# A change to a kernel

A Trainium2 kernel in Tile for eight cores. Each change is traced through the code before it is run; then its result is given, and at the end why.

## The inputs

From the reference program:

~~~python
D_MODEL = 1024
BATCH = 1
SEQ = 256
DEPTH = 2
GRID_W = 64
HEAD_DIM = 64
RMS_EPS = 1e-6
NEG_INF = -1e30
Q_BLOCK = 128
A_HEADS = 4
NA_ROWS_MAX = 8
NA_COLS = 16
B_HEADS = 4
DILATED_BRANCHES = ((128, 1), (512, 4), (2048, 16))
C_HEADS = 8
C_KV_HEADS = 2
ROPE_THETA = 10000.0
A_W = A_HEADS * HEAD_DIM
B_W = B_HEADS * HEAD_DIM
C_W = C_HEADS * HEAD_DIM
C_KV_W = C_KV_HEADS * HEAD_DIM
MIX_W = A_W + B_W + C_W
IN_SPLITS = (A_W, A_W, A_W, B_W, B_W, B_W, C_W, C_KV_W, C_KV_W)
IN_COLS = sum(IN_SPLITS)
N_GROUPS = 4
EXPERTS_PER_GROUP = 8
N_EXPERTS = N_GROUPS * EXPERTS_PER_GROUP
TOP_K_IN_GROUP = 2
D_EXPERT = 512
MOE_BLOCK = 256
kernel_name = "hybrid_na_dilated_gqa_hiermoe_encoder"
_drawn_inputs = setup_float32
def setup_float32(seed: int = 0) -> dict:
    key = jax.random.key(0)
    ks = jax.random.split(key, 16)
    f32 = jnp.float32
    nrm = jax.random.normal
    return {
        "x": nrm(ks[0], (BATCH, SEQ, D_MODEL), f32),
        "norm1_g": 1.0 + 0.05 * nrm(ks[1], (DEPTH, D_MODEL), f32),
        "w_in": nrm(ks[2], (DEPTH, D_MODEL, IN_COLS), f32) * D_MODEL ** -0.5,
        "qk_norm_g": 1.0 + 0.05 * nrm(ks[3], (DEPTH, 3, 2, HEAD_DIM), f32),
        "na_rpb": 0.1 * nrm(ks[4], (DEPTH, A_HEADS, 2 * NA_ROWS_MAX - 1, 2 * NA_COLS - 1), f32),
        "mix_norm_g": 1.0 + 0.05 * nrm(ks[5], (DEPTH, MIX_W), f32),
        "w_out": nrm(ks[6], (DEPTH, MIX_W, D_MODEL), f32) * MIX_W ** -0.5,
        "norm2_g": 1.0 + 0.05 * nrm(ks[7], (DEPTH, D_MODEL), f32),
        "w_router_group": nrm(ks[8], (DEPTH, D_MODEL, N_GROUPS), f32) * D_MODEL ** -0.5,
        "b_router_group": 0.01 * nrm(ks[9], (DEPTH, N_GROUPS), f32),
        "w_router_expert": nrm(ks[10], (DEPTH, D_MODEL, N_EXPERTS), f32) * D_MODEL ** -0.5,
        "b_router_expert": 0.01 * nrm(ks[11], (DEPTH, N_EXPERTS), f32),
        "w_gate": nrm(ks[12], (DEPTH, N_EXPERTS, D_MODEL, D_EXPERT), f32) * D_MODEL ** -0.5,
        "w_up": nrm(ks[13], (DEPTH, N_EXPERTS, D_MODEL, D_EXPERT), f32) * D_MODEL ** -0.5,
        "w_down": nrm(ks[14], (DEPTH, N_EXPERTS, D_EXPERT, D_MODEL), f32) * D_EXPERT ** -0.5,
    }
def setup_float32(seed=0):
    import zlib
    import numpy as np
    out = dict(_drawn_inputs(seed))
    spreads = {}
    factors = {'b_router_group': 5.938, 'b_router_expert': 3.823}
    for name, (base, spread) in spreads.items():
        noise = np.random.default_rng([zlib.crc32(name.encode()), seed]).standard_normal(out[name].shape)
        drawn = base * np.exp(spread * noise) if base else spread * noise
        out[name] = jnp.asarray(drawn.astype(out[name].dtype))
    for name, factor in factors.items():
        out[name] = (out[name] * factor).astype(out[name].dtype)
    return out
def setup_inputs():
    return {k: jnp.asarray(v).astype(jnp.bfloat16) for k, v in setup_float32(0).items()}
~~~

## The kernel

This version passes the check below. Parts that the changes do not touch are left out, as marked.

~~~python
import math
import ml_dtypes
import numpy as np
import concourse.bass as bass
import concourse.tile as tile
from concourse import mybir
BF = mybir.dt.bfloat16
F32 = mybir.dt.float32
ALU = mybir.AluOpType
ACT = mybir.ActivationFunctionType
X = mybir.AxisListType.X
ALLC = ("core_a", "core_b", "hbm")
GROUPS = [list(range(8))]
EPS = 1e-6
CAP = 128
def input_shard_spec():
    return {
        "x": (None, ALLC, None),
        "w_gate": (None, ALLC, None, None),
        "w_up": (None, ALLC, None, None),
        "w_down": (None, ALLC, None, None),
    }
def _tok(R, j, t):
    return 32 * R + 2 * t + j
def _const_f32():
    p = np.arange(128)
    cols = {}
# ... lines 28 to 46 left out
    off, out = {}, []
    o = 0
    for k, v in cols.items():
        off[k] = (o, v.shape[1])
        o += v.shape[1]
        out.append(np.broadcast_to(v, (128, v.shape[1])))
    return np.concatenate(out, 1).astype(np.float32), off
def _const_bf():
    p = np.arange(128)
    cols = {}
# ... lines 57 to 64 left out
    off, out = {}, []
    o = 0
    for k, v in cols.items():
        off[k] = (o, v.shape[1])
# ... lines 69 to 71 left out
def _bias_tables():
# ... lines 73 to 75 left out
    for core in range(8):
        for j in range(2):
# ... lines 78 to 84 left out
            else:
                h = core - 4
                slope = 2.0 ** (-8.0 * (h + 1) / 4)
                d = np.abs(q[:, None] - keys[None])
                cnt = (d <= 64).astype(int) + ((d % 4 == 0) & (d <= 256)) + ((d % 16 == 0) & (d <= 1024))
                b = np.where(cnt > 0, -slope * d + np.log(np.maximum(cnt, 1)), -1e30)
            b = np.where(b < -1e29, b, b * 8.0)
            hi = b.astype(ml_dtypes.bfloat16).astype(np.float64)
            lo = np.where(b < -1e29, 0.0, b - hi)
            tabs[core, :, 0, j * 256:(j + 1) * 256] = hi
            tabs[core, :, 1, j * 256:(j + 1) * 256] = lo
    flip = np.zeros((2, 128, 128), np.float32)
    for r in range(4):
        for u in range(32):
            flip[0, 32 * r + 31 - u, 32 * r + u] = 8.0
    return tabs.astype(ml_dtypes.bfloat16), flip.astype(ml_dtypes.bfloat16)
def kernel(tc, ins, outs):
    nc = tc.nc
# ... lines 103 to 106 left out
    cf_d = nc.inline_tensor(cf_np, name="cf_tab")
    cb_d = nc.inline_tensor(cb_np, name="cb_tab")
    tab_d = nc.inline_tensor(tab_np, name="bias_tab")
    flip_d = nc.inline_tensor(flip_np, name="flip_tab")
    pid = nc.sync.partition_id()
    pida = nc.scalar.partition_id()
    import contextlib
    with contextlib.ExitStack() as ctx:
        const = ctx.enter_context(tc.sbuf_pool(name="const", bufs=1))
        wexp = ctx.enter_context(tc.sbuf_pool(name="wexp", bufs=5))
        wattn = ctx.enter_context(tc.sbuf_pool(name="wattn", bufs=1))
        ex = ctx.enter_context(tc.sbuf_pool(name="ex", bufs=1))
        sb = ctx.enter_context(tc.sbuf_pool(name="sb", bufs=1))
        sm = ctx.enter_context(tc.sbuf_pool(name="sm", bufs=2))
# ... lines 121 to 123 left out
        gub = [psg.tile([128, 2, 2, 128], F32, name=f"gub{i}") for i in range(2)]
        for g in gub:
            nc.vector.memset(g[:], 0.0)
        def mmt(shape, dt=F32, name="mmt"):
            return psm.tile(shape, dt, tag="mm", name=name)
        def tt(shape, dt=F32, name="tt"):
            return pst.tile(shape, dt, tag="t", name=name)
        cf = const.tile([128, cf_np.shape[1]], F32, name="cf")
        cb = const.tile([128, cb_np.shape[1]], BF, name="cb")
        def CF(k):
            o, n = cf_off[k]
            return cf[:, o:o + n]
        def CB(k):
            o, n = cb_off[k]
            return cb[:, o:o + n]
        xin = const.tile([128, 256], BF, name="xin")
        for c in range(4):
            (nc.sync, nc.scalar)[c % 2].dma_start(
                out=xin[32 * c:32 * c + 32, :],
                in_=ins["x"][0, :, c * 256:(c + 1) * 256].rearrange("(t j) f -> j t f", j=2))
        gn_in = const.tile([128, 4, 256], BF, name="gn_in")
        nc.sync.dma_start(out=cf[:], in_=cf_d[:])
        nc.scalar.dma_start(out=cb[:], in_=cb_d[:])
        for i, nm in ((0, "norm1_g"), (2, "norm2_g"), (1, "norm1_g"), (3, "norm2_g")):
            nc.scalar.dma_start(
                out=gn_in[:, i, :],
                in_=ins[nm][i % 2, :].rearrange("(c f) -> c f", c=4).unsqueeze(1).broadcast_to([4, 32, 256]))
        tab = const.tile([128, 2, 512], BF, name="tab")
        flip = const.tile([128, 128], BF, name="flip")
        bulk_q = []
        depth = 4
        def bulk(out, in_):
            i = nc.sync.dma_start(out=out, in_=in_)
            if len(bulk_q) >= depth:
                tc.add_manual_dep(i.ins, bulk_q[-depth].ins.name,
                                  mybir.DependencyInfo(mybir.DependencyClass.Sync, mybir.DependencyReason.DATA), reason="pace")
            bulk_q.append(i)
        win_t, wout_t, mixg_t, gqk_t, rpbP_t, wr_t, rb_t = [], [], [], [], [], [], []
        def load_attn_weights(l):
            win = wattn.tile([128, 8, 384], BF, name="win", bufs=1)
            w = ins["w_in"][l].rearrange("(k p) n -> p k n", p=128)
            ab = (pid // 4) * 768 + (pid % 4) * 64
            starts = [ab, pid * 64 + 1536, ab + 256, (pid // 4) * 64 + 2048, ab + 512, (pid // 4) * 64 + 2176]
            for i, s in enumerate(starts):
                bulk(win[:, :, 64 * i:64 * i + 64], w[:, :, bass.ds(s, 64)])
            win_t.append(win)
        def load_small(l):
            gq = wattn.tile([128, 4, 64], BF, name="gq", bufs=2)
            qk = ins["qk_norm_g"]
            src = qk[l, bass.ds(pida // 4, 1), :, :]
            nc.scalar.dma_start(out=gq[:, 0:4:2, :], in_=src.broadcast_to([128, 2, 64]))
            nc.scalar.dma_start(out=gq[:, 1:4:2, :], in_=qk[l, 2:3, :, :].broadcast_to([128, 2, 64]))
            gqk_t.append(gq)
            rp = wattn.tile([128, 2, 256], BF, name="rp", bufs=1)
            for j in range(2):
                for r in range(4):
                    off = l * 1860 + (pida % 4) * 465 + ((7 - r) * 31 + 15 - j - 62)
                    a = bass.AP(tensor=ins["na_rpb"], offset=off, ap=[[2, 32], [31, 4], [1, 64]])
                    nc.scalar.dma_start(out=rp[32 * r:32 * r + 32, j, :].rearrange("p (a b) -> p a b", a=4), in_=a)
            rpbP_t.append(rp)
            mg = wattn.tile([128, 8], BF, name="mg", bufs=2)
            for s in range(2):
                nc.scalar.dma_start(out=mg[64 * s:64 * s + 64, :],
                                    in_=ins["mix_norm_g"][l, 512 * s:512 * s + 512].rearrange("(r d) -> d r", d=64))
            mixg_t.append(mg)
            wrb = wattn.tile([128, 8, 36], BF, name="wrb", bufs=1)
            nc.scalar.dma_start(out=wrb[:, :, 0:4], in_=ins["w_router_group"][l].rearrange("(k p) n -> p k n", p=128))
            nc.scalar.dma_start(out=wrb[:, :, 4:36], in_=ins["w_router_expert"][l].rearrange("(k p) n -> p k n", p=128))
            wr = wattn.tile([128, 8, 36], F32, name="wr", bufs=2)
            nc.gpsimd.tensor_copy(wr[:], wrb[:])
            wr_t.append(wr)
            rbb = wattn.tile([32, 36], BF, name="rbb", bufs=1)
            nc.scalar.dma_start(out=rbb[:, 0:4], in_=ins["b_router_group"][l:l + 1, :].broadcast_to([32, 4]))
            nc.scalar.dma_start(out=rbb[:, 4:36], in_=ins["b_router_expert"][l:l + 1, :].broadcast_to([32, 32]))
            rb_t.append(rbb)
        def load_wout(l):
            wo = wattn.tile([128, 8, 1024], BF, name="wo", bufs=1)
            for s in range(2):
                for hh in range(4):
                    bulk(wo[64 * s:64 * s + 64, 2 * hh:2 * hh + 2, :],
                         ins["w_out"][l, 512 * s + 128 * hh:512 * s + 128 * hh + 128, :].rearrange("(r d) n -> d r n", d=64))
            wout_t.append(wo)
        wts = []
        def load_experts(l):
            res = []
            for e in range(4):
                wg = wexp.tile([128, 8, 512], BF, name="wg")
                wu = wexp.tile([128, 8, 512], BF, name="wu", bufs=4)
                wd = wexp.tile([128, 4, 1024], BF, name="wd", bufs=4)
                for src, dst in ((ins["w_gate"], wg), (ins["w_up"], wu), (ins["w_down"], wd)):
                    kk = dst.shape[1]
                    v = src[l, e].rearrange("(k p) n -> p k n", p=128)
                    for hh in range(4):
                        ks = slice(hh * kk // 4, (hh + 1) * kk // 4)
                        bulk(dst[:, ks, :], v[:, ks, :])
                res.append((wg, wu, wd))
            wts.append(res)
        load_attn_weights(0)
        nc.scalar.dma_start(out=tab[:], in_=tab_d[bass.ds(pida, 1)].rearrange("o p a b -> (o p) a b"))
        nc.scalar.dma_start(out=flip[:], in_=flip_d[bass.ds(pida // 4, 1)].rearrange("o p a -> (o p) a"))
        load_small(0)
        load_wout(0)
        load_experts(0)
        load_attn_weights(1)
        load_small(1)
        load_wout(1)
        load_experts(1)
        eps_t = const.tile([128, 1], F32, name="eps_t")
        nc.vector.memset(eps_t[:], EPS)
        eps64 = const.tile([128, 1], F32, name="eps64")
        nc.vector.memset(eps64[:], EPS)
        hTall = [ex.tile([128, 8, 256], BF, name="hTall")] * 2
        orc = [ex.tile([128, 2, 128], BF, name=f"orc{l}") for l in range(2)]
        h2all = [ex.tile([128, 8, 256], BF, name="h2all")] * 2
        wrc = [ex.tile([128, 2, 4], F32, name=f"wrc{l}") for l in range(2)]
        yrc = [ex.tile([128, 2, 1024], BF, name="yrc")] * 2
        oall = hTall[0]
        lgp = ex.tile([32, 8], F32, name="lgp")
        nc.vector.memset(lgp[:], -3e38)
        shared = [hTall[0], *orc, h2all[0], *wrc, yrc[0]]
        nc.scalar.preload_act_table_set("natural_log_exp_and_others")
        xf = sb.tile([128, 256], F32, name="xf", bufs=2)
        nc.vector.tensor_copy(xf[:], xin[:])
        with tc.collective(replica_groups=GROUPS, shared_outs=[t[:] for t in shared], sems=11) as cc:
            sems = cc.sems
            def rms_scale(x):
                sq = sm.tile([128, 256], F32, name="sq", tag="s1k", bufs=3)
                ss = sm.tile([128, 1], F32, name="ss")
                nc.scalar.activation(sq[:], x[:], ACT.Square, accum_out=ss[:])
                ps = tt([128, 1], name="ps_ss")
                nc.tensor.matmul(ps[:], lhsT=CF("b4"), rhs=ss[:], start=True, stop=True)
                ln = sm.tile([128, 1], F32, name="ln")
                nc.scalar.activation(ln[:], ps[:], ACT.Ln, bias=eps_t[:])
                r = sm.tile([128, 1], F32, name="r")
                nc.scalar.activation(r[:], ln[:], ACT.Exp, scale=-0.5)
                return r
            for l in range(2):
                S = sems[5 * l:5 * l + 5]
                r1 = rms_scale(xf)
                h = sm.tile([128, 256], BF, name="h")
# ... lines 264 to 267 left out
                hTo = sb.tile([128, 256], BF, name="hTo")
                nc.vector.tensor_copy(hTo[:], pt[:].rearrange("p a b -> p (a b)"))
                cc.remote_dma_broadcast_einops(hTall[l][:], hTo[:], remote_sem=S[0], repeat="R p f -> S p R f")
                cc.wait_inc(S[0], 16, acquire=[hTall[l][:]])
                gq = gqk_t[l]
                gcos = sb.tile([128, 2, 2, 64], F32, name="gcos")
                gsin = sb.tile([128, 2, 2, 64], F32, name="gsin")
                gC8 = gq[:, 1:4:2, :]
                for j in range(2):
                    for qk in range(2):
                        nc.gpsimd.tensor_tensor(gcos[:, j, qk, :], gC8[:, qk, :], CF("cos")[:, 64 * j:64 * j + 64], ALU.mult)
                        gv = gC8[:, qk, :].rearrange("p (a s f) -> p a s f", a=2, s=2)
                        sv = CF("sin")[:, 64 * j:64 * j + 64].rearrange("p (a s f) -> p a s f", a=2, s=2)
                        ov = gsin[:, j, qk, :].rearrange("p (a s f) -> p a s f", a=2, s=2)
                        for s in range(2):
                            nc.gpsimd.tensor_tensor(ov[:, :, s, :], gv[:, :, 1 - s, :], sv[:, :, s, :], ALU.mult)
                hTr = sb.tile([128, 2, 8, 8, 16], BF, name="hTr", tag="A4")
                hsrc = hTall[l][:].rearrange("p r (k j t) -> p j k r t", k=8, j=2)
                nc.vector.tensor_copy(hTr[:, 0], hsrc[:, 0])
                nc.scalar.copy(hTr[:, 1], hsrc[:, 1])
                qkT = sb.tile([128, 2, 2, 128], BF, name="qkT")
                V = sb.tile([128, 2, 128], BF, name="V")
                for j in range(2):
# ... lines 291 to 295 left out
                    sq = sm.tile([128, 4, 64], F32, name="sqp", tag="s1k", bufs=3)
                    nc.scalar.activation(sq[:].rearrange("p a b -> p (a b)"), pp[:, 0:256], ACT.Square)
                    ss4 = sm.tile([128, 4], F32, name="ss4")
                    nc.vector.tensor_reduce(ss4[:], sq[:], X, ALU.add)
                    ln4 = sm.tile([128, 4], F32, name="ln4")
                    nc.scalar.activation(ln4[:], ss4[:], ACT.Ln, bias=eps64[:], scale=1.0 / 64)
                    r4 = sm.tile([128, 4], F32, name="r4")
                    nc.scalar.activation(r4[:], ln4[:], ACT.Exp, scale=-0.5, bias=0.0)
                    ppv = pp[:, 0:256].rearrange("p (q s d) -> p q s d", q=2, s=2)
                    un = sm.tile([128, 2, 2, 64], F32, name="un", tag="s1k", bufs=3)
                    nc.vector.tensor_tensor(un[:, :, 0, :], ppv[:, :, 0, :], gq[:, 0:4:2, :], ALU.mult)
                    ca = sm.tile([128, 2, 64], F32, name="ca")
                    nc.vector.tensor_tensor(ca[:], ppv[:, :, 1, :], gcos[:, j], ALU.mult)
                    cs = sm.tile([128, 2, 64], F32, name="cs")
                    for s in range(2):
# ... lines 311 to 315 left out
                    qk = sm.tile([128, 4, 64], BF, name="qk")
# ... lines 317 to 327 left out
                for s in range(2):
                    for j in range(2):
                        nc.tensor.matmul(scs[s][:, 256 * j:256 * j + 256], lhsT=qkT[64 * s:64 * s + 64, 0, j, :],
                                         rhs=kT[64 * s:64 * s + 64], start=(s == 1), stop=(s == 1))
                    if s == 0:
                        nc.tensor.matmul(scs[0][:], lhsT=CB("ident"), rhs=tab[:, 1, :], start=False, stop=True)
                mx = sm.tile([128, 4], F32, name="mx")
                nm = sm.tile([128, 4], F32, name="nm")
                lsum = sm.tile([128, 4], F32, name="lsum")
                PP = sb.tile([128, 2, 4, 256], BF, name="PP", tag="B4")
                P = PP[:, 0]
                for s in range(2):
                    nc.vector.tensor_reduce(mx[:, 2 * s:2 * s + 2], scs[s][:].rearrange("p (a b) -> p a b", a=2), X, ALU.max)
                    nc.vector.tensor_scalar(nm[:, 2 * s:2 * s + 2], mx[:, 2 * s:2 * s + 2], -0.125, None, ALU.mult)
                    for j in range(2):
                        i = 2 * s + j
                        nc.scalar.activation(P[:, i, :], scs[s][:, 256 * j:256 * j + 256], ACT.Exp, bias=nm[:, i:i + 1],
                                             scale=0.125, accum_out=lsum[:, i:i + 1])
                rl = sm.tile([128, 4], F32, name="rl")
                nc.vector.reciprocal(rl[:], lsum[:])
                PT = PP[:, 1].rearrange("p a (b c) -> p a b c", b=2)
                op = mmt([128, 2, 128], name="op")
# ... lines 350 to 364 left out
                O = sb.tile([128, 2, 128], BF, name="O")
# ... lines 366 to 370 left out
                osq = sm.tile([128, 2, 2, 64], F32, name="osq", tag="s1k", bufs=3)
                orv = orc[l][:].rearrange("p j (s d) -> p j s d", s=2)
                nc.vector.tensor_tensor(osq[:], orv, orv, ALU.mult)
                oss = sm.tile([128, 2, 2], F32, name="oss")
                nc.vector.tensor_reduce(oss[:].rearrange("p s j -> p j s"), osq[:], X, ALU.add)
                pg = tt([128, 4], name="pg")
                nc.tensor.matmul(pg[:, 0:2], lhsT=CF("gab"), rhs=oss[:, 0, :], start=True, stop=True)
                nc.tensor.matmul(pg[:, 2:4], lhsT=CF("gc"), rhs=oss[:, 1, :], start=True, stop=True)
                lng = sm.tile([128, 4], F32, name="lng")
                nc.scalar.activation(lng[:], pg[:], ACT.Ln, bias=eps_t[:])
                rg = sm.tile([128, 2, 2], F32, name="rg")
                nc.scalar.activation(rg[:].rearrange("p s j -> p (s j)"), lng[:], ACT.Exp, scale=-0.5)
                On = sb.tile([128, 2, 128], BF, name="On")
                nc.vector.tensor_tensor(On[:].rearrange("p j (s d) -> p j s d", s=2), orv,
                                        rg[:].rearrange("p s j -> p j s").unsqueeze(3).broadcast_to([128, 2, 2, 64]), ALU.mult)
                po = tt([128, 2, 128], BF, name="po")
                for j in range(2):
                    nc.tensor.transpose(po[:, j, :], On[:, j, :], CB("ident"))
                OT = sb.tile([128, 8, 2, 16], BF, name="OT")
                nc.vector.tensor_tensor(OT[:].rearrange("p r j t -> p j r t"),
# ... lines 391 to 398 left out
                x1 = sb.tile([128, 256], F32, name="x1")
                nc.vector.tensor_tensor(x1[:], xo[:], xf[:], ALU.add)
                r2 = rms_scale(x1)
                h2f = sb.tile([128, 256], F32, name="h2f")
                nc.vector.scalar_tensor_tensor(h2f[:], x1[:], r2[:], gn_in[:, 2 + l, :], ALU.mult, ALU.mult)
                h2b = sb.tile([128, 256], BF, name="h2b")
# ... lines 405 to 408 left out
                for b in range(2):
                    nc.tensor.transpose(phf[:, 128 * b:128 * b + 128], h2f[:, 128 * b:128 * b + 128], CF("identf"))
                hTf = sb.tile([128, 256], F32, name="hTf")
                nc.scalar.copy(hTf[:], phf[:])
                pl = tt([32, 36], name="pl")
                for b in range(2):
                    for c in range(4):
                        nc.tensor.matmul(pl[:], lhsT=hTf[:, 128 * b + 32 * c:128 * b + 32 * c + 32], rhs=wr_t[l][:, 2 * c + b, :],
                                         start=(b == 0 and c == 0), stop=(b == 1 and c == 3))
                lg = sm.tile([32, 32], F32, name="lg")
                nc.vector.tensor_tensor(lgp[:, 0:4], pl[:, 0:4], rb_t[l][:, 0:4], ALU.add)
                nc.vector.tensor_tensor(lg[:], pl[:, 4:36], rb_t[l][:, 4:36], ALU.add)
                g8v = sm.tile([32, 8], F32, name="g8v")
                g8i = sm.tile([32, 8], mybir.dt.uint32, name="g8i")
                nc.vector.max(g8v[:], lgp[:])
                nc.vector.max_index(g8i[:], g8v[:], lgp[:])
                gi = sm.tile([32, 1], F32, name="gi")
                nc.vector.tensor_copy(gi[:], g8i[:, 0:1])
                pen = sm.tile([32, 4], F32, name="pen")
                nc.vector.tensor_scalar(pen[:], CF("iota")[0:32, 0:4], gi[:], -1e30, ALU.not_equal, ALU.mult)
                em = sm.tile([32, 4, 8], F32, name="em")
                nc.vector.tensor_tensor(em[:], lg[:].rearrange("p (a b) -> p a b", a=4),
                                        pen[:].unsqueeze(2).broadcast_to([32, 4, 8]), ALU.add)
                ngm = sm.tile([32, 1], F32, name="ngm")
                nc.vector.tensor_scalar(ngm[:], g8v[:, 0:1], -1.0, None, ALU.mult)
                gex = sm.tile([32, 4], F32, name="gex")
                gsum = sm.tile([32, 1], F32, name="gsum")
                nc.scalar.activation(gex[:], lgp[:, 0:4], ACT.Exp, bias=ngm[:], accum_out=gsum[:])
                emf = em[:].rearrange("p a b -> p (a b)")
                e8v = sm.tile([32, 8], F32, name="e8v")
                e8i = sm.tile([32, 8], mybir.dt.uint32, name="e8i")
                nc.vector.max(e8v[:], emf)
                nc.vector.max_index(e8i[:], e8v[:], emf)
                dl = sm.tile([32, 1], F32, name="dl")
                nc.vector.tensor_tensor(dl[:], e8v[:, 1:2], e8v[:, 0:1], ALU.subtract)
                ed = sm.tile([32, 1], F32, name="ed")
                nc.scalar.activation(ed[:], dl[:], ACT.Exp)
                ei = sm.tile([32, 2], F32, name="ei")
                nc.vector.tensor_copy(ei[:], e8i[:, 0:2])
                den = sm.tile([32, 1], F32, name="den")
                nc.vector.scalar_tensor_tensor(den[:], ed[:], 1.0, gsum[:], ALU.add, ALU.mult)
                ww = sm.tile([32, 2], F32, name="ww")
                nc.vector.reciprocal(ww[:, 0:1], den[:])
                nc.vector.tensor_tensor(ww[:, 1:2], ww[:, 0:1], ed[:], ALU.mult)
                W1 = sm.tile([32, 32], F32, name="W1")
                W2 = sm.tile([32, 32], F32, name="W2")
                nc.vector.tensor_scalar(W1[:], CF("iota")[0:32, 0:32], ei[:, 0:1], ww[:, 0:1], ALU.is_equal, ALU.mult)
                nc.vector.tensor_scalar(W2[:], CF("iota")[0:32, 0:32], ei[:, 1:2], ww[:, 1:2], ALU.is_equal, ALU.mult)
                Wo = sm.tile([32, 32], F32, name="Wo")
                nc.vector.tensor_tensor(Wo[:], W1[:], W2[:], ALU.add)
                cc.remote_dma_broadcast_einops(wrc[l][:], Wo[:], remote_sem=S[3],
                                               rearrange="R (j t) (S e) -> S (R t) j e", sizes={"t": 16, "e": 4})
                cc.wait_inc(S[2], 16, acquire=[h2all[l][:]])
                cc.wait_inc(S[3], 16, acquire=[wrc[l][:]])
                nc.scalar.preload_act_table_set("silu_and_others")
                M = sm.tile([128, 2, 4], BF, name="M")
                nc.vector.tensor_scalar(M[:], wrc[l][:], 0.0, None, ALU.is_gt)
                M0 = sm.tile([128, 8], BF, name="M0")
                nc.vector.memset(M0[:, 0:4], 0.0)
                nc.vector.tensor_copy(M0[:, 4:8], M[:, 0, :])
                pr = tt([128, 2, 4], name="pr")
                nc.tensor.matmul(pr[:].rearrange("p a b -> p (a b)"), lhsT=CB("ones"), rhs=M0[:], start=True, stop=False)
                nc.tensor.matmul(pr[:].rearrange("p a b -> p (a b)"), lhsT=CB("tri"), rhs=M[:].rearrange("p a b -> p (a b)"), start=False, stop=True)
                rk = sm.tile([128, 2, 4], F32, name="rk")
                nc.vector.scalar_tensor_tensor(rk[:], pr[:], 1.0, M[:], ALU.add, ALU.mult)
                nc.vector.tensor_scalar(rk[:], rk[:], -1.0, None, ALU.add)
                G = sb.tile([128, 2, 4, 128], BF, name="G")
                GW = sb.tile([128, 2, 4, 128], BF, name="GW")
                iob = CF("iota").unsqueeze(1).broadcast_to([128, 2, 128])
                for hf in range(2):
                    for j in range(2):
                        es = slice(2 * hf, 2 * hf + 2)
                        nc.vector.tensor_tensor(G[:, j, es], iob, rk[:, j, es].unsqueeze(2).broadcast_to([128, 2, 128]), ALU.is_equal)
                xg = [sb.tile([128, 8, 128], BF, name=f"xg{e}") for e in range(4)]
                for e in range(4):
                    for h2 in range(2):
                        pgx = mmt([128, 4, 128], name="pgx")
                        for k4 in range(4):
                            kt = 4 * h2 + k4
                            for j in range(2):
                                nc.tensor.matmul(pgx[:, k4, :], lhsT=h2all[l][:, 2 * (kt // 2) + j, 128 * (kt % 2):128 * (kt % 2) + 128],
                                                 rhs=G[:, j, e], start=(j == 0), stop=(j == 1))
                        if h2 == 0:
                            nc.vector.tensor_copy(xg[e][:, 0:4, :], pgx[:])
                        else:
                            nc.scalar.copy(xg[e][:, 4:8, :], pgx[:])
                for j in range(2):
                    nc.gpsimd.tensor_tensor(GW[:, j], G[:, j], wrc[l][:, j, :].unsqueeze(2).broadcast_to([128, 4, 128]), ALU.mult)
                Sc = sb.tile([128, 4, 2, 128], BF, name="Sc")
# ... lines 498 to 504 left out
                for e in range(4):
                    wg, wu, wd = wts[l][e]
                    hh = sm.tile([128, 4, 128], BF, name="hh")
                    for half in range(2):
                        pgu = gub[half]
                        for gi_, wt in enumerate((wg, wu)):
                            for f2 in range(2):
                                ft = 2 * half + f2
                                for k in range(8):
                                    nc.tensor.matmul(pgu[:, gi_, f2, :], lhsT=wt[:, k, 128 * ft:128 * ft + 128],
                                                     rhs=xg[e][:, k, :], start=(k == 0), stop=(k == 7))
                        sg = sm.tile([128, 2, 128], F32, name="sg", tag="s1k", bufs=3)
                        nc.scalar.activation(sg[:], pgu[:, 0], ACT.Silu)
                        nc.vector.tensor_tensor(hh[:, 2 * half:2 * half + 2, :], sg[:], pgu[:, 1], ALU.mult)
                    yb = sm.tile([128, 2, 512], BF, name="yb")
                    pys = [tt([128, 512], name=f"py{n}") for n in range(2)]
                    for n in range(2):
                        for ft in range(4):
# ... lines 523 to 529 left out
                yT = sb.tile([128, 2, 1024], BF, name="yT", tag="B4")
                for j in range(2):
                    nc.vector.tensor_copy(yT[:, j, 0:512], ys[2 * j][:])
                    nc.scalar.copy(yT[:, j, 512:1024], ys[2 * j + 1][:])
                cc.remote_dma_broadcast_einops(yrc[l][:], yT[:], remote_sem=S[4], rearrange="R (S t) j f -> S (R t) j f")
                cc.wait_inc(S[4], 16, acquire=[yrc[l][:]])
                nc.scalar.preload_act_table_set("natural_log_exp_and_others")
# ... lines 537 to 541 left out
                if l == 0:
                    xf = sb.tile([128, 256], F32, name="xf", bufs=2)
                    nc.vector.tensor_tensor(xf[:], px[:], x1[:], ALU.add)
                else:
                    ob = sb.tile([128, 256], BF, name="ob")
# ... lines 547 to 555 left out
~~~

## The check

Each version is built for the chip and then run in the instruction-level simulator with its race detector on. The run must end, and the outputs must be finite and agree with the reference within bounds. A version can fail by a data race, a semaphore race, a deadlock, NaN or inf, wrong values, a read of memory that it has not written, or a refusal by the build. The simulator fills memory that was never written with NaN and refuses most reads of bytes that still belong to an earlier tile. Tile gives a tile its slot at its first write; tiles of one tag take their slots in the order in which the code first writes them, while other ready work may be reordered; a deadlock over slots is found when the kernel is built. The race detector takes semaphore waits and drains, with what follows from them, as order. Queue order serves between TensorE's matmuls and transposes, except in the row-tile case below; on another engine it does not order a compute instruction's write after an earlier compute instruction's read, whatever the distance. It also counts as data races, when nothing orders them, two engines on one PSUM bank and 32-partition quadrant, reads included; two matmuls from different row tiles of one tiling mode into one bank and quadrant; and two Pool instructions in which different Q7 cores both read or both write the same 16 partitions, the cores being counted from each operand's start partition. A wait on an engine's compute instruction covers its earlier compute instructions. Most reads of SBUF or PSUM bytes last written under another tensor's name are refused, padding included.

## Change 1, to the kernel above

~~~diff
--- before.py
+++ after.py
@@ -88,7 +88,6 @@
                 d = np.abs(q[:, None] - keys[None])
                 cnt = (d <= 64).astype(int) + ((d % 4 == 0) & (d <= 256)) + ((d % 16 == 0) & (d <= 1024))
                 b = np.where(cnt > 0, -slope * d + np.log(np.maximum(cnt, 1)), -1e30)
-            b = np.where(b < -1e29, b, b * 8.0)
             hi = b.astype(ml_dtypes.bfloat16).astype(np.float64)
             lo = np.where(b < -1e29, 0.0, b - hi)
             tabs[core, :, 0, j * 256:(j + 1) * 256] = hi
@@ -96,7 +95,7 @@
     flip = np.zeros((2, 128, 128), np.float32)
     for r in range(4):
         for u in range(32):
-            flip[0, 32 * r + 31 - u, 32 * r + u] = 8.0
+            flip[0, 32 * r + 31 - u, 32 * r + u] = 1.0
     return tabs.astype(ml_dtypes.bfloat16), flip.astype(ml_dtypes.bfloat16)
 def kernel(tc, ins, outs):
     nc = tc.nc
@@ -109,7 +108,6 @@
     tab_d = nc.inline_tensor(tab_np, name="bias_tab")
     flip_d = nc.inline_tensor(flip_np, name="flip_tab")
     pid = nc.sync.partition_id()
-    pida = nc.scalar.partition_id()
     import contextlib
     with contextlib.ExitStack() as ctx:
         const = ctx.enter_context(tc.sbuf_pool(name="const", bufs=1))
@@ -138,16 +136,19 @@
             return cb[:, o:o + n]
         xin = const.tile([128, 256], BF, name="xin")
         for c in range(4):
-            (nc.sync, nc.scalar)[c % 2].dma_start(
+            nc.sync.dma_start(
                 out=xin[32 * c:32 * c + 32, :],
                 in_=ins["x"][0, :, c * 256:(c + 1) * 256].rearrange("(t j) f -> j t f", j=2))
         gn_in = const.tile([128, 4, 256], BF, name="gn_in")
+        small_q = []
+        def small(out, in_):
+            small_q.append((out, in_))
+        def ld_gn(l):
+            for i, nm in ((0, "norm1_g"), (2, "norm2_g")):
+                small(gn_in[:, i + l, :], ins[nm][l, :].rearrange("(c f) -> c f", c=4).unsqueeze(1).broadcast_to([4, 32, 256]))
         nc.sync.dma_start(out=cf[:], in_=cf_d[:])
-        nc.scalar.dma_start(out=cb[:], in_=cb_d[:])
-        for i, nm in ((0, "norm1_g"), (2, "norm2_g"), (1, "norm1_g"), (3, "norm2_g")):
-            nc.scalar.dma_start(
-                out=gn_in[:, i, :],
-                in_=ins[nm][i % 2, :].rearrange("(c f) -> c f", c=4).unsqueeze(1).broadcast_to([4, 32, 256]))
+        nc.sync.dma_start(out=cb[:], in_=cb_d[:])
+        ld_gn(0)
         tab = const.tile([128, 2, 512], BF, name="tab")
         flip = const.tile([128, 128], BF, name="flip")
         bulk_q = []
@@ -158,6 +159,9 @@
                 tc.add_manual_dep(i.ins, bulk_q[-depth].ins.name,
                                   mybir.DependencyInfo(mybir.DependencyClass.Sync, mybir.DependencyReason.DATA), reason="pace")
             bulk_q.append(i)
+            if small_q:
+                o, i_ = small_q.pop(0)
+                nc.sync.dma_start(out=o, in_=i_)
         win_t, wout_t, mixg_t, gqk_t, rpbP_t, wr_t, rb_t = [], [], [], [], [], [], []
         def load_attn_weights(l):
             win = wattn.tile([128, 8, 384], BF, name="win", bufs=1)
@@ -170,31 +174,29 @@
         def load_small(l):
             gq = wattn.tile([128, 4, 64], BF, name="gq", bufs=2)
             qk = ins["qk_norm_g"]
-            src = qk[l, bass.ds(pida // 4, 1), :, :]
-            nc.scalar.dma_start(out=gq[:, 0:4:2, :], in_=src.broadcast_to([128, 2, 64]))
-            nc.scalar.dma_start(out=gq[:, 1:4:2, :], in_=qk[l, 2:3, :, :].broadcast_to([128, 2, 64]))
+            src = qk[l, bass.ds(pid // 4, 1), :, :]
+            small(out=gq[:, 0:4:2, :], in_=src.broadcast_to([128, 2, 64]))
+            small(out=gq[:, 1:4:2, :], in_=qk[l, 2:3, :, :].broadcast_to([128, 2, 64]))
             gqk_t.append(gq)
             rp = wattn.tile([128, 2, 256], BF, name="rp", bufs=1)
             for j in range(2):
                 for r in range(4):
-                    off = l * 1860 + (pida % 4) * 465 + ((7 - r) * 31 + 15 - j - 62)
+                    off = l * 1860 + (pid % 4) * 465 + ((7 - r) * 31 + 15 - j - 62)
                     a = bass.AP(tensor=ins["na_rpb"], offset=off, ap=[[2, 32], [31, 4], [1, 64]])
-                    nc.scalar.dma_start(out=rp[32 * r:32 * r + 32, j, :].rearrange("p (a b) -> p a b", a=4), in_=a)
+                    small(out=rp[32 * r:32 * r + 32, j, :].rearrange("p (a b) -> p a b", a=4), in_=a)
             rpbP_t.append(rp)
             mg = wattn.tile([128, 8], BF, name="mg", bufs=2)
             for s in range(2):
-                nc.scalar.dma_start(out=mg[64 * s:64 * s + 64, :],
+                small(out=mg[64 * s:64 * s + 64, :],
                                     in_=ins["mix_norm_g"][l, 512 * s:512 * s + 512].rearrange("(r d) -> d r", d=64))
             mixg_t.append(mg)
             wrb = wattn.tile([128, 8, 36], BF, name="wrb", bufs=1)
-            nc.scalar.dma_start(out=wrb[:, :, 0:4], in_=ins["w_router_group"][l].rearrange("(k p) n -> p k n", p=128))
-            nc.scalar.dma_start(out=wrb[:, :, 4:36], in_=ins["w_router_expert"][l].rearrange("(k p) n -> p k n", p=128))
-            wr = wattn.tile([128, 8, 36], F32, name="wr", bufs=2)
-            nc.gpsimd.tensor_copy(wr[:], wrb[:])
-            wr_t.append(wr)
+            small(out=wrb[:, :, 0:4], in_=ins["w_router_group"][l].rearrange("(k p) n -> p k n", p=128))
+            small(out=wrb[:, :, 4:36], in_=ins["w_router_expert"][l].rearrange("(k p) n -> p k n", p=128))
+            wr_t.append(wrb)
             rbb = wattn.tile([32, 36], BF, name="rbb", bufs=1)
-            nc.scalar.dma_start(out=rbb[:, 0:4], in_=ins["b_router_group"][l:l + 1, :].broadcast_to([32, 4]))
-            nc.scalar.dma_start(out=rbb[:, 4:36], in_=ins["b_router_expert"][l:l + 1, :].broadcast_to([32, 32]))
+            small(out=rbb[:, 0:4], in_=ins["b_router_group"][l:l + 1, :].broadcast_to([32, 4]))
+            small(out=rbb[:, 4:36], in_=ins["b_router_expert"][l:l + 1, :].broadcast_to([32, 32]))
             rb_t.append(rbb)
         def load_wout(l):
             wo = wattn.tile([128, 8, 1024], BF, name="wo", bufs=1)
@@ -218,20 +220,20 @@
                         bulk(dst[:, ks, :], v[:, ks, :])
                 res.append((wg, wu, wd))
             wts.append(res)
+        small(out=tab[:], in_=tab_d[bass.ds(pid, 1)].rearrange("o p a b -> (o p) a b"))
+        small(out=flip[:], in_=flip_d[bass.ds(pid // 4, 1)].rearrange("o p a -> (o p) a"))
+        load_small(0)
         load_attn_weights(0)
-        nc.scalar.dma_start(out=tab[:], in_=tab_d[bass.ds(pida, 1)].rearrange("o p a b -> (o p) a b"))
-        nc.scalar.dma_start(out=flip[:], in_=flip_d[bass.ds(pida // 4, 1)].rearrange("o p a -> (o p) a"))
-        load_small(0)
         load_wout(0)
         load_experts(0)
+        assert not small_q
+        ld_gn(1)
+        load_small(1)
         load_attn_weights(1)
-        load_small(1)
         load_wout(1)
         load_experts(1)
-        eps_t = const.tile([128, 1], F32, name="eps_t")
-        nc.vector.memset(eps_t[:], EPS)
-        eps64 = const.tile([128, 1], F32, name="eps64")
-        nc.vector.memset(eps64[:], EPS)
+        nhalf = const.tile([128, 4], F32, name="nhalf")
+        nc.vector.memset(nhalf[:], -0.5)
         hTall = [ex.tile([128, 8, 256], BF, name="hTall")] * 2
         orc = [ex.tile([128, 2, 128], BF, name=f"orc{l}") for l in range(2)]
         h2all = [ex.tile([128, 8, 256], BF, name="h2all")] * 2
@@ -241,7 +243,6 @@
         lgp = ex.tile([32, 8], F32, name="lgp")
         nc.vector.memset(lgp[:], -3e38)
         shared = [hTall[0], *orc, h2all[0], *wrc, yrc[0]]
-        nc.scalar.preload_act_table_set("natural_log_exp_and_others")
         xf = sb.tile([128, 256], F32, name="xf", bufs=2)
         nc.vector.tensor_copy(xf[:], xin[:])
         with tc.collective(replica_groups=GROUPS, shared_outs=[t[:] for t in shared], sems=11) as cc:
@@ -252,10 +253,12 @@
                 nc.scalar.activation(sq[:], x[:], ACT.Square, accum_out=ss[:])
                 ps = tt([128, 1], name="ps_ss")
                 nc.tensor.matmul(ps[:], lhsT=CF("b4"), rhs=ss[:], start=True, stop=True)
-                ln = sm.tile([128, 1], F32, name="ln")
-                nc.scalar.activation(ln[:], ps[:], ACT.Ln, bias=eps_t[:])
-                r = sm.tile([128, 1], F32, name="r")
-                nc.scalar.activation(r[:], ln[:], ACT.Exp, scale=-0.5)
+                return rsqrt(ps[:], [128, 1], 1.0, "r")
+            def rsqrt(src, shape, scale, name):
+                v = sm.tile(shape, F32, name=name + "v")
+                nc.vector.tensor_scalar(v[:], src, scale, EPS, ALU.mult, ALU.add)
+                r = sm.tile(shape, F32, name=name)
+                nc.gpsimd.tensor_tensor(r[:], v[:], nhalf[:, 0:shape[1]], ALU.pow)
                 return r
             for l in range(2):
                 S = sems[5 * l:5 * l + 5]
@@ -272,7 +275,10 @@
                 gq = gqk_t[l]
                 gcos = sb.tile([128, 2, 2, 64], F32, name="gcos")
                 gsin = sb.tile([128, 2, 2, 64], F32, name="gsin")
-                gC8 = gq[:, 1:4:2, :]
+                gs = sb.tile([128, 4, 64], F32, name="gs")
+                nc.gpsimd.tensor_scalar(gs[:, 0:2, :], gq[:, 0:2, :], 0.125, None, ALU.mult)
+                nc.gpsimd.tensor_copy(gs[:, 2:4, :], gq[:, 2:4, :])
+                gC8 = gs[:, 1:4:2, :]
                 for j in range(2):
                     for qk in range(2):
                         nc.gpsimd.tensor_tensor(gcos[:, j, qk, :], gC8[:, qk, :], CF("cos")[:, 64 * j:64 * j + 64], ALU.mult)
@@ -284,7 +290,7 @@
                 hTr = sb.tile([128, 2, 8, 8, 16], BF, name="hTr", tag="A4")
                 hsrc = hTall[l][:].rearrange("p r (k j t) -> p j k r t", k=8, j=2)
                 nc.vector.tensor_copy(hTr[:, 0], hsrc[:, 0])
-                nc.scalar.copy(hTr[:, 1], hsrc[:, 1])
+                nc.vector.tensor_copy(hTr[:, 1], hsrc[:, 1])
                 qkT = sb.tile([128, 2, 2, 128], BF, name="qkT")
                 V = sb.tile([128, 2, 128], BF, name="V")
                 for j in range(2):
@@ -297,13 +303,10 @@
                     nc.scalar.activation(sq[:].rearrange("p a b -> p (a b)"), pp[:, 0:256], ACT.Square)
                     ss4 = sm.tile([128, 4], F32, name="ss4")
                     nc.vector.tensor_reduce(ss4[:], sq[:], X, ALU.add)
-                    ln4 = sm.tile([128, 4], F32, name="ln4")
-                    nc.scalar.activation(ln4[:], ss4[:], ACT.Ln, bias=eps64[:], scale=1.0 / 64)
-                    r4 = sm.tile([128, 4], F32, name="r4")
-                    nc.scalar.activation(r4[:], ln4[:], ACT.Exp, scale=-0.5, bias=0.0)
+                    r4 = rsqrt(ss4[:], [128, 4], 1.0 / 64, "r4")
                     ppv = pp[:, 0:256].rearrange("p (q s d) -> p q s d", q=2, s=2)
                     un = sm.tile([128, 2, 2, 64], F32, name="un", tag="s1k", bufs=3)
-                    nc.vector.tensor_tensor(un[:, :, 0, :], ppv[:, :, 0, :], gq[:, 0:4:2, :], ALU.mult)
+                    nc.vector.tensor_tensor(un[:, :, 0, :], ppv[:, :, 0, :], gs[:, 0:4:2, :], ALU.mult)
                     ca = sm.tile([128, 2, 64], F32, name="ca")
                     nc.vector.tensor_tensor(ca[:], ppv[:, :, 1, :], gcos[:, j], ALU.mult)
                     cs = sm.tile([128, 2, 64], F32, name="cs")
@@ -331,18 +334,16 @@
                                          rhs=kT[64 * s:64 * s + 64], start=(s == 1), stop=(s == 1))
                     if s == 0:
                         nc.tensor.matmul(scs[0][:], lhsT=CB("ident"), rhs=tab[:, 1, :], start=False, stop=True)
-                mx = sm.tile([128, 4], F32, name="mx")
                 nm = sm.tile([128, 4], F32, name="nm")
                 lsum = sm.tile([128, 4], F32, name="lsum")
                 PP = sb.tile([128, 2, 4, 256], BF, name="PP", tag="B4")
                 P = PP[:, 0]
                 for s in range(2):
-                    nc.vector.tensor_reduce(mx[:, 2 * s:2 * s + 2], scs[s][:].rearrange("p (a b) -> p a b", a=2), X, ALU.max)
-                    nc.vector.tensor_scalar(nm[:, 2 * s:2 * s + 2], mx[:, 2 * s:2 * s + 2], -0.125, None, ALU.mult)
+                    nc.vector.tensor_reduce(nm[:, 2 * s:2 * s + 2], scs[s][:].rearrange("p (a b) -> p a b", a=2), X, ALU.max, negate=True)
                     for j in range(2):
                         i = 2 * s + j
                         nc.scalar.activation(P[:, i, :], scs[s][:, 256 * j:256 * j + 256], ACT.Exp, bias=nm[:, i:i + 1],
-                                             scale=0.125, accum_out=lsum[:, i:i + 1])
+                                             accum_out=lsum[:, i:i + 1])
                 rl = sm.tile([128, 4], F32, name="rl")
                 nc.vector.reciprocal(rl[:], lsum[:])
                 PT = PP[:, 1].rearrange("p a (b c) -> p a b c", b=2)
@@ -376,13 +377,10 @@
                 pg = tt([128, 4], name="pg")
                 nc.tensor.matmul(pg[:, 0:2], lhsT=CF("gab"), rhs=oss[:, 0, :], start=True, stop=True)
                 nc.tensor.matmul(pg[:, 2:4], lhsT=CF("gc"), rhs=oss[:, 1, :], start=True, stop=True)
-                lng = sm.tile([128, 4], F32, name="lng")
-                nc.scalar.activation(lng[:], pg[:], ACT.Ln, bias=eps_t[:])
-                rg = sm.tile([128, 2, 2], F32, name="rg")
-                nc.scalar.activation(rg[:].rearrange("p s j -> p (s j)"), lng[:], ACT.Exp, scale=-0.5)
+                rg = rsqrt(pg[:], [128, 4], 1.0, "rg")
                 On = sb.tile([128, 2, 128], BF, name="On")
                 nc.vector.tensor_tensor(On[:].rearrange("p j (s d) -> p j s d", s=2), orv,
-                                        rg[:].rearrange("p s j -> p j s").unsqueeze(3).broadcast_to([128, 2, 2, 64]), ALU.mult)
+                                        rg[:].rearrange("p (s j) -> p j s", s=2).unsqueeze(3).broadcast_to([128, 2, 2, 64]), ALU.mult)
                 po = tt([128, 2, 128], BF, name="po")
                 for j in range(2):
                     nc.tensor.transpose(po[:, j, :], On[:, j, :], CB("ident"))
@@ -410,10 +408,12 @@
                     nc.tensor.transpose(phf[:, 128 * b:128 * b + 128], h2f[:, 128 * b:128 * b + 128], CF("identf"))
                 hTf = sb.tile([128, 256], F32, name="hTf")
                 nc.scalar.copy(hTf[:], phf[:])
+                wrf = sb.tile([128, 8, 36], F32, name="wrf")
+                nc.gpsimd.tensor_copy(wrf[:], wr_t[l][:])
                 pl = tt([32, 36], name="pl")
                 for b in range(2):
                     for c in range(4):
-                        nc.tensor.matmul(pl[:], lhsT=hTf[:, 128 * b + 32 * c:128 * b + 32 * c + 32], rhs=wr_t[l][:, 2 * c + b, :],
+                        nc.tensor.matmul(pl[:], lhsT=hTf[:, 128 * b + 32 * c:128 * b + 32 * c + 32], rhs=wrf[:, 2 * c + b, :],
                                          start=(b == 0 and c == 0), stop=(b == 1 and c == 3))
                 lg = sm.tile([32, 32], F32, name="lg")
                 nc.vector.tensor_tensor(lgp[:, 0:4], pl[:, 0:4], rb_t[l][:, 0:4], ALU.add)
@@ -449,6 +449,7 @@
                 nc.vector.scalar_tensor_tensor(den[:], ed[:], 1.0, gsum[:], ALU.add, ALU.mult)
                 ww = sm.tile([32, 2], F32, name="ww")
                 nc.vector.reciprocal(ww[:, 0:1], den[:])
+                nc.vector.tensor_scalar(ww[:, 0:1], ww[:, 0:1], 0.5, None, ALU.mult)
                 nc.vector.tensor_tensor(ww[:, 1:2], ww[:, 0:1], ed[:], ALU.mult)
                 W1 = sm.tile([32, 32], F32, name="W1")
                 W2 = sm.tile([32, 32], F32, name="W2")
@@ -460,7 +461,6 @@
                                                rearrange="R (j t) (S e) -> S (R t) j e", sizes={"t": 16, "e": 4})
                 cc.wait_inc(S[2], 16, acquire=[h2all[l][:]])
                 cc.wait_inc(S[3], 16, acquire=[wrc[l][:]])
-                nc.scalar.preload_act_table_set("silu_and_others")
                 M = sm.tile([128, 2, 4], BF, name="M")
                 nc.vector.tensor_scalar(M[:], wrc[l][:], 0.0, None, ALU.is_gt)
                 M0 = sm.tile([128, 8], BF, name="M0")
@@ -472,6 +472,17 @@
                 rk = sm.tile([128, 2, 4], F32, name="rk")
                 nc.vector.scalar_tensor_tensor(rk[:], pr[:], 1.0, M[:], ALU.add, ALU.mult)
                 nc.vector.tensor_scalar(rk[:], rk[:], -1.0, None, ALU.add)
+                pc = tt([128, 4], name="pc")
+                for j in range(2):
+                    nc.tensor.matmul(pc[:], lhsT=CB("ones"), rhs=M[:, j, :], start=(j == 0), stop=(j == 1))
+                cnt = sm.tile([128, 4], mybir.dt.int32, name="cnt")
+                nc.vector.tensor_scalar(cnt[:], pc[:], 1.0, float(CAP), ALU.max, ALU.min)
+                shp, mvs = [], []
+                for e in range(4):
+                    n_e = nc.tensor.value_load(cnt[0:1, e:e + 1], min_val=1, max_val=CAP)
+                    sr = nc.tensor.shape_register(4 * l + e)
+                    mvs.append(nc.tensor.move_shape([sr], [[(1, n_e)]]))
+                    shp.append(sr)
                 G = sb.tile([128, 2, 4, 128], BF, name="G")
                 GW = sb.tile([128, 2, 4, 128], BF, name="GW")
                 iob = CF("iota").unsqueeze(1).broadcast_to([128, 2, 128])
@@ -486,8 +497,10 @@
                         for k4 in range(4):
                             kt = 4 * h2 + k4
                             for j in range(2):
-                                nc.tensor.matmul(pgx[:, k4, :], lhsT=h2all[l][:, 2 * (kt // 2) + j, 128 * (kt % 2):128 * (kt % 2) + 128],
-                                                 rhs=G[:, j, e], start=(j == 0), stop=(j == 1))
+                                with tc.issue_after(mvs[e].ins):
+                                    nc.tensor.matmul(pgx[:, k4, :].shape_from_register(shp[e]),
+                                                     lhsT=h2all[l][:, 2 * (kt // 2) + j, 128 * (kt % 2):128 * (kt % 2) + 128],
+                                                     rhs=G[:, j, e].shape_from_register(shp[e]), start=(j == 0), stop=(j == 1))
                         if h2 == 0:
                             nc.vector.tensor_copy(xg[e][:, 0:4, :], pgx[:])
                         else:
@@ -511,10 +524,13 @@
                             for f2 in range(2):
                                 ft = 2 * half + f2
                                 for k in range(8):
-                                    nc.tensor.matmul(pgu[:, gi_, f2, :], lhsT=wt[:, k, 128 * ft:128 * ft + 128],
-                                                     rhs=xg[e][:, k, :], start=(k == 0), stop=(k == 7))
+                                    with tc.issue_after(mvs[e].ins):
+                                        nc.tensor.matmul(pgu[:, gi_, f2, :].shape_from_register(shp[e]), lhsT=wt[:, k, 128 * ft:128 * ft + 128],
+                                                         rhs=xg[e][:, k, :].shape_from_register(shp[e]), start=(k == 0), stop=(k == 7))
+                        th = sm.tile([128, 2, 128], F32, name="th", tag="s1k", bufs=3)
+                        nc.scalar.activation(th[:], pgu[:, 0], ACT.Tanh, scale=0.5)
                         sg = sm.tile([128, 2, 128], F32, name="sg", tag="s1k", bufs=3)
-                        nc.scalar.activation(sg[:], pgu[:, 0], ACT.Silu)
+                        nc.vector.scalar_tensor_tensor(sg[:], th[:], 1.0, pgu[:, 0], ALU.add, ALU.mult)
                         nc.vector.tensor_tensor(hh[:, 2 * half:2 * half + 2, :], sg[:], pgu[:, 1], ALU.mult)
                     yb = sm.tile([128, 2, 512], BF, name="yb")
                     pys = [tt([128, 512], name=f"py{n}") for n in range(2)]
@@ -533,7 +549,6 @@
                     nc.scalar.copy(yT[:, j, 512:1024], ys[2 * j + 1][:])
                 cc.remote_dma_broadcast_einops(yrc[l][:], yT[:], remote_sem=S[4], rearrange="R (S t) j f -> S (R t) j f")
                 cc.wait_inc(S[4], 16, acquire=[yrc[l][:]])
-                nc.scalar.preload_act_table_set("natural_log_exp_and_others")
                 px = mmt([128, 256], name="px")
                 for j in range(2):
                     for c in range(4):
~~~

### Trace

1. The diff, in order.
   - `_bias_tables`: the factor 8 leaves `b`, and `flip` becomes 1.0.
   - `pida` goes, and every load moves to `nc.sync`. `small_q` queues the small loads and `bulk` pops one per call.
   - `wr` (F32, two bufs) goes; `wr_t` now holds `wrb` (BF, one buf). `ld_gn` and the small loads come before the weights.
   - `eps_t` and `eps64` give way to `nhalf` [128,4]. The three table preloads go.
   - `rsqrt` (Vector, then Pool `pow`) replaces Ln and Exp in three places.
   - `gs` scales rows 0:2 by 0.125, and the second `hTr` copy moves to Vector.
   - `nm` comes from a negated max, and the Exp loses scale 0.125.
   - `wrf` is a Pool cast. `ww` is halved.
   - `pc` (tag "t"), `cnt`, four `value_load`s and shape registers 4l+e are added.
   - The `pgx` (tag "mm") and `gub` matmuls get `shape_from_register(shp[e])`.
   - Silu becomes Tanh plus a Vector product; `th` joins tag "s1k".

2. Scale of the scores. Is the factor of eight kept? Previously Exp(0.125·score) had bias and flip times 8. Now `gs[:, 0:2, :]` scales both query gains (index 0 is the branch's, index 1 is C's), `gs[:, 2:4, :]` keeps the keys, bias and flip are unscaled, and Exp has scale 1. `gsin` and `gcos` read `gC8 = gs[:, 1:4:2, :]`, and `un` reads `gs[:, 0:4:2, :]`. All four rows are written first, by Pool. The maximum is negated, so the Exp bias is −max. The arithmetic agrees.

3. Queue of small loads. Before layer 0: `ld_gn` 2, tab and flip 2, and `load_small` 2+8+2+2+2 = 16, which makes 20. The bulks are 6+8+48 = 62, so the queue empties by the sixth bulk of `wo` and the assert holds. Layer 1: 18 items against another 62 bulks. Item 15 (`wrb`, one buf) pops at the first expert bulk and waits until `wrf` of layer 0 has read the old `wrb`. Can that wait close a cycle on the sync queue? Everything layer 0 loads is written before it, and `wrf` of layer 0 needs only the old `wrb`, so the cast it waits for needs nothing behind it. The pace edges point backwards as well.

4. `rsqrt`. `rms_scale` names it before its definition in the body, but the call comes after both are defined. For `pg` the source is PSUM read by Vector, and Pool touches only `v`, `nhalf` and `r`, all SBUF. Shapes [128,1] and [128,4] fit `nhalf[:, 0:shape[1]]`. `rg` is now flat [128,4] with s outer, and "p (s j) -> p j s" matches `oss[p,s,j]`. Pool operands all start at partition 0, so core k stays on its own 16 partitions.

5. Silu. (tanh(g/2)+1)·g = 2·silu(g). `ww[:, 0:1]` is halved before `ww[:, 1:2]` is formed from it, so both weights carry 0.5. `M` tests only `> 0`, which is unchanged. The product reads one PSUM tensor (`pgu[:, 0]`) and one SBUF tensor, within the one-PSUM-input rule that the Trainium skill gives in "PSUM — Partial Sum Buffer". `th` and `sg` are 1 KiB each, the size of that tag's other tiles; `sg` reads `th`, and the third slot remains.

6. Space. The two `wr` buffers release 2304 bytes per partition; `wrf` takes 1152 and `gs` 1024. The rest is a few small statistic tiles with others removed. The total does not grow.

7. Counts. `pc` is the ones matrix times `M` over both j, so row 0 holds the tokens of each local expert. There are 256 tokens, each choosing 2 of 32 experts, for an average of 16. `cnt` is clamped to 1..128. With n_e = 16, the right operand `G[:, j, e]` and the output `pgx[:, k4, :]` both cover 16 columns.

8. `gub` with short shapes. The matmuls write `pgu[:, gi_, f2, 0:n_e]`, while Tanh and the product read all 128 columns. Who wrote the other 112? `nc.vector.memset(g[:], 0.0)` ran once at the start on these very tiles, which persist under one name. For e = 0 of layer 0 they are zeros. Later they hold finite values of an earlier expert, in slots at or past the count; slot ranks stop at n_e−1, so `G` is zero there. This closes on the memset.

9. `pgx` with short shapes. Is the same cover present? `pgx = mmt([128, 4, 128], name="pgx")` is a fresh tile in a slot of tag "mm" for each of the 8 (e, h2) pairs. No memset follows. First trip, e = 0, h2 = 0, k4 = 0: j = 0 with start writes columns 0..15, and j = 1 adds to the same columns. k4 = 1..3 write 128..143, 256..271 and 384..399. Then `nc.vector.tensor_copy(xg[e][:, 0:4, :], pgx[:])` reads all 512 columns, 448 of them unwritten by this tile. Does `start=True` fill them? By the same page, `first_mm` clears only the written-bits over the bank and leaves the data alone. The slot's previous holders are tiles such as `op`, under other names, or bytes never written. A middle trip (e = 1, h2 = 1) goes through `nc.scalar.copy` in the same way, and the last (e = 3, h2 = 1) likewise.

10. Would a full count save it? Only n_e = 128 fills each group of 128, which would put half of all tokens on one expert, for each expert in turn. Four local experts share at most 512 picks over 256 tokens, and there are eight cores. So on some core a short count is certain. The later matmuls do read only `xg[e][:, k, 0:n_e]`, but the copy out of PSUM has already read the rest.

11. Order of the register. `issue_after(mvs[e].ins)` puts the matmuls behind the move on TensorE's queue, and layers use different registers, 0..3 and 4..7. `value_load` reads `cnt`, which Tile tracks. No hole appears here. How the builder treats a shape register in its dependency tracking is not printed.

12. Weighing. Lines left out of the three table builders affect only constants. Steps 2 to 8 close. Step 9 occurs in layer 0 on the first short expert, whatever the schedule, ahead of any output. Forecast: the simulator refuses the copy of `pgx` for bytes that the tile never wrote.

Verdict before the run: it reads memory that it has not written, or goes out of bounds (chance of passing: 7 in 100).

### Result

The version read memory that it had not written, or went out of bounds.

~~~text
concourse.bass_interp.WorkerFailure: Worker process crashed during simulation: 1 (exit code 1), 2 (exit code 1), 3 (exit code 1), 4 (exit code 1), 5 (exit code 1), 6 (exit code 1), 8 (exit code 1)
Worker 1 raised RuntimeError: Attempt to read data for psum tensor pgx_704 (id: 22) accessed memory that's potentially conflicting with
- scC_460 (line 126, id: 10)
(The other workers' errors are in this exception's `raised`, and on stderr.)
~~~

## Trying a fix

Step 9 found it: `pgx_704` is a `pgx` with short shapes, and `scC_460`, allocated at line 126 (`mmt`'s return), last wrote the slot's bytes beyond the count. Each `pgx` needs its own full write before the matmuls, as the memset gives `gub`.

~~~diff
--- before.py
+++ after.py
@@ -495,4 +495,5 @@
                     for h2 in range(2):
                         pgx = mmt([128, 4, 128], name="pgx")
+                        nc.vector.memset(pgx[:], 0.0)
                         for k4 in range(4):
                             kt = 4 * h2 + k4
~~~

The memset gives all 512 columns of every `pgx` a value under its own name. Starting matmuls clear written-bits, not data, so the uncounted columns stay zero for both copies. Tile orders memset, matmuls and copy, and no space is added. The slot claim by Vector closes no cycle. What remains is the later handling of shape registers and moves, which the first fault stopped short of testing, and any value error behind it. Chance of passing: 77 in 100.

The patched version passed the check.

The run confirms that a whole-tile memset ahead of the matmuls is enough; it was not run on a chip. It cures the read: all 512 columns of each `pgx` are now written under its own name. The short matmuls of the change stay. The price is eight Vector memsets per layer, and each tile's matmuls now wait for its memset. The printed lines show no second tile that needs this.

## Why change 1 failed

The deciding rule is the check's: most reads of bytes last written under another tensor's name are refused, and the copy of `pgx` is among them. The PSUM page adds that `first_mm` clears bits, not data, so a start cannot stand in for a write. Before the change each matmul wrote all 128 columns of its group.

On a chip the stale columns would land in `xg[e]`, and the gate and up matmuls read only `xg[e][:, k, :].shape_from_register(shp[e])`. By the printed code the checker alone objects; not run on a chip. So the memset only quiets the check: no printed line uses the values it sets in the uncounted columns once the copies have put them in `xg[e]`.

The trace in hindsight. The forecast was right. Step 9 decided it, with step 10 showing that a short count is certain on some core.

One step is false. Step 3 says "the queue empties by the sixth bulk of `wo`". Twenty items pop one per bulk, and 6 for `win` plus 8 for `wo` make 14, so the twentieth pops at the sixth expert bulk. The assert still holds, since 62 exceed 20.

Step 9 named `op` as an example of an earlier holder; the message names `scC_460`, whose allocating call is on left-out lines. The patched version keeps the short writes of steps 8 and 9, step 4's Pool `pow` and step 11's registers, so the simulator accepts them.

To carry over. When a change shortens a matmul's output by a runtime count, check every later read of that PSUM tile: a rotating slot read at full width needs its other columns written under its own name, as a persistent tile cleared once has.
